# A change to a kernel

A Trainium2 kernel in raw Bass for eight cores. Each change is traced through the code before it is run; then its result is given, and at the end why.

## The inputs

From the reference program:

~~~python
D_MODEL = 1024
BATCH = 16
SEQ = 4096
DEPTH = 1
DEC_BATCH = 8
DEC_SEQ = 16
PAST_LEN = 4096
N_ATT_HEADS = 8
HEAD_DIM = 64
ATT_DIM = N_ATT_HEADS * HEAD_DIM
N_CONV_GROUPS = 8
CONV_DIM = N_CONV_GROUPS * HEAD_DIM
CONV_WIDTH = 3
D_FF = 4 * D_MODEL
Q_BLOCK = 128
NORM_EPS = 1e-6
PROJ_DIM = 3 * ATT_DIM + N_ATT_HEADS + 3 * CONV_DIM
ATT_SCALE = HEAD_DIM ** -0.5
def setup_inputs(seed: int = 0) -> dict:
    key = jax.random.key(seed)
    ks = jax.random.split(key, 24)
    def nrm(k, shape, scale=1.0):
        return jax.random.normal(k, shape, jnp.float32) * scale
    return {
        'x_prompt': nrm(ks[0], (BATCH, SEQ, D_MODEL)),
        'x_sample': nrm(ks[1], (DEC_BATCH, DEC_SEQ, D_MODEL)),
        'cache_k': nrm(ks[2], (DEPTH, DEC_BATCH, PAST_LEN, N_ATT_HEADS, HEAD_DIM)),
        'cache_v': nrm(ks[3], (DEPTH, DEC_BATCH, PAST_LEN, N_ATT_HEADS, HEAD_DIM)),
        'cache_logf': jax.nn.log_sigmoid(3.0 + nrm(ks[4], (DEPTH, DEC_BATCH, PAST_LEN, N_ATT_HEADS))),
        'cache_conv': nrm(ks[5], (DEPTH, DEC_BATCH, CONV_WIDTH - 1, CONV_DIM), 0.5),
        'c_prompt': nrm(ks[6], (BATCH, D_MODEL)),
        'c_sample': nrm(ks[7], (DEC_BATCH, D_MODEL)),
        'w_ada': nrm(ks[8], (DEPTH, D_MODEL, 6 * D_MODEL), 0.2 * D_MODEL ** -0.5),
        'b_ada': nrm(ks[9], (DEPTH, 6 * D_MODEL), 0.01),
        'g_norm1': 1.0 + nrm(ks[10], (DEPTH, D_MODEL), 0.05),
        'g_norm2': 1.0 + nrm(ks[11], (DEPTH, D_MODEL), 0.05),
        'w_in': nrm(ks[12], (DEPTH, D_MODEL, PROJ_DIM), D_MODEL ** -0.5),
        'b_f': 3.0 + nrm(ks[13], (DEPTH, N_ATT_HEADS), 0.5),
        'w_conv': nrm(ks[14], (DEPTH, CONV_WIDTH, CONV_DIM), CONV_WIDTH ** -0.5),
        'g_attn_out': 1.0 + nrm(ks[15], (DEPTH, ATT_DIM), 0.05),
        'g_conv_out': 1.0 + nrm(ks[16], (DEPTH, CONV_DIM), 0.05),
        'w_out': nrm(ks[17], (DEPTH, D_MODEL, D_MODEL), D_MODEL ** -0.5),
        'w_up': nrm(ks[18], (DEPTH, D_MODEL, D_FF), D_MODEL ** -0.5),
        'w_down': nrm(ks[19], (DEPTH, D_FF, D_MODEL), D_FF ** -0.5),
        'w_ada_final': nrm(ks[20], (D_MODEL, 2 * D_MODEL), 0.2 * D_MODEL ** -0.5),
        'b_ada_final': nrm(ks[21], (2 * D_MODEL,), 0.01),
        'g_final': 1.0 + nrm(ks[22], (D_MODEL,), 0.05),
    }
~~~

## The kernel

This version passes the check below. Parts that the changes do not touch are left out, as marked.

~~~python
import contextlib
import numpy as np
import concourse.bass as bass
import concourse.mybir as mybir
from concourse.bass_utils import run_bass_kernel_spmd
F32 = mybir.dt.float32
BF16 = mybir.dt.bfloat16
AF = mybir.ActivationFunctionType
ALU = mybir.AluOpType
D = 1024
NH = 8
HD = 64
ATT = 512
CONV = 512
DFF = 4096
PROJ = 3080
EPS = 1e-6
ATT_SCALE = HD ** -0.5
NCORES = 8
GW = 512
LOOK = 3
PAIR_FILL = 14
OFF_FILL = 9
class Group:
    def __init__(self, idx, si, g, ntok, hist, first, last):
        self.idx, self.si, self.g = idx, si, g
        self.W = min(GW, ntok - g * GW)
        self.ntl = (self.W + 127) // 128
        self.TW = min(128, self.W)
        self.t0 = g * GW
        self.j0 = hist + self.t0 // 128
        self.nk = self.j0 + self.ntl
        self.first, self.last = first, last
        self.sample = hist > 0
        self.steps = [(hl, j) for hl in range(4) for j in range(self.nk)]
# ... lines 36 to 72 left out
class Plan:
    def __init__(self, groups, PT):
        self.groups = groups
        self.bank, self.ordinal, self.before = {}, {}, {}
        self.count = [0] * 8
# ... lines 78 to 82 left out
        NG = len(groups)
        n = ntri = noff = nfac = 0
        for G in groups:
            i = G.idx
            self.step0[i], self.tri0[i], self.off0[i], self.fac0[i] = n, ntri, noff, nfac
# ... lines 88 to 96 left out
        for it in range(-1, NG + 1):
            A = groups[it] if 0 <= it < NG else None
            B = groups[it - 1] if it >= 1 else None
            C = groups[it + 1] if it + 1 < NG else None
# ... lines 101 to 167 left out
    def use(self, key, bank=None, counted=True):
        if bank is None:
            bank = self.ring % 4
            self.ring += 1
        self.bank[key], self.ordinal[key] = bank, self.count[bank]
        self.before[key] = self.latest[bank]
        self.latest[bank] = key
        if counted:
            self.count[bank] += 1
    def block(self, key, last_use):
        self.block_of[key] = len(self.blocks)
        self.blocks.append((key, last_use))
def build_program(cfg):
    S = cfg["S"]
    NSEQ = cfg["NSEQ"]
    PAST = cfg["P"]
    T = cfg["T"]
    PT = PAST // 128
    nc = bass.Bass("TRN2", target_bir_lowering=False)
    def din(name, shape, dt=F32):
        return nc.dram_tensor(name, list(shape), dt, kind="ExternalInput").ap()
    def dout(name, shape, dt=F32):
        return nc.dram_tensor(name, list(shape), dt, kind="ExternalOutput").ap()
    def dscr(name, shape, dt):
        return nc.dram_tensor(name, list(shape), dt, kind="Internal").ap()
# ... lines 193 to 228 left out
    wdn_b = dscr("wdn_b", [DFF, D], BF16)
    groups = []
    def add_groups(s_):
        for g in range(S // GW):
            groups.append(Group(len(groups), s_, g, S, 0, g == 0, g == S // GW - 1))
    add_groups(0)
    groups.append(Group(len(groups), 2, 0, T, PT, True, True))
    for s_ in range(1, NSEQ):
        add_groups(s_)
    NG = len(groups)
    plan = Plan(groups, PT)
    c0_ = 3 * ATT + NH
    in_col = {"q": 0, "k": ATT, "v": 2 * ATT, "b": c0_, "c": c0_ + CONV, "u": c0_ + 2 * CONV}
    def group(it):
        return groups[it] if 0 <= it < NG else None
    def x_rows(G):
        return xs if G.sample else xp[G.si]
    def out_rows(G):
        return (ys, ks, vs, lfs, convs) if G.sample else (yp[G.si], kp[G.si], vp[G.si], lfp[G.si], convp[G.si])
    stack = contextlib.ExitStack()
    def sbuf(name, shape, dt):
        return stack.enter_context(nc.sbuf_tensor(name, list(shape), dt))
    def view(t, off, shape, dt):
        es = 2 if dt == BF16 else 4
        n = int(np.prod(shape[1:]))
        ap = t[:, off // 4:(off + n * es) // 4]
        if dt != F32:
            ap = ap.bitcast(dt)
        if len(shape) == 3:
            ap = ap.rearrange("p (a b) -> p a b", b=shape[2])
        elif len(shape) == 4:
            ap = ap.rearrange("p (a b c) -> p a b c", b=shape[2], c=shape[3])
        return ap
# ... lines 262 to 325 left out
    psum = stack.enter_context(nc.psum_tensor("ps", [128, 8, 512], F32))
    EPSC, SSP, LNP, RSP, SSF, LNF, RSF, SSN, LNN, RSN, STL, STR = 0, 4, 8, 12, 16, 20, 24, 28, 32, 36, 40, 48
    def sem(name):
        return stack.enter_context(nc.semaphore(name))
# ... lines 330 to 335 left out
    d_w = [sem("wring_in%d" % i) for i in range(3)]
    s_silu, s_ce, s_modr, s_mc, s_modc = sem("silu"), sem("c_exp"), sem("modr"), sem("modcol"), sem("modc_made")
    s_arow, d_modd, d_gt1, d_wo, s_fold, d_wob = (sem("A_row"), sem("mod_rows_out"), sem("gt1_in"), sem("wout_in"),
                                                  sem("wout_scaled"), sem("wout_out"))
# ... lines 340 to 362 left out
    s_lcj, s_lc, s_ckT = sem("cache_F_step"), sem("cache_F"), sem("ckT_made")
    ntl0 = [int(v) for v in np.cumsum([0] + [G.ntl for G in groups])]
    tiles_before = [[sum(G.ntl > tl for G in groups[:i]) for tl in range(4)] for i in range(NG + 1)]
    def freed(key):
        k = key[0]
# ... lines 368 to 382 left out
        if k == "v":
            return s_v, ntl0[i] + key[2] + 1
        if k == "S" or k == "SA":
            return s_P, plan.step0[i] + key[2] + 1
        if k == "O":
# ... lines 388 to 392 left out
        if k == "dn":
            return s_dn, 2 * ntl0[i] + key[2] * groups[i].ntl + key[3] + 1
        if k == "st":
            return s_sl, i + 1
        if k == "tp":
            return (s_hPD, s_hPA)[key[2] % 2], 4 * i + 2 * (key[2] // 2) + 2
        if k == "tn":
            return (s_hND, s_hNA)[key[2] % 2], 4 * i + 2 * (key[2] // 2) + 2
        if k == "ot" or k == "ob":
            return s_o, 2 * (2 * ntl0[i] + key[2] * groups[i].ntl + key[3]) + (1 if k == "ot" else 2)
        if k == "u":
            return s_u, 4 * i + key[2] + 1
# ... lines 405 to 413 left out
    def bank(key):
        return psum[:, plan.bank[key], :]
    def claim(e, key):
        old = plan.before[key]
        if old is not None:
            e.wait_ge(*freed(old))
    def written(e, key):
        e.wait_ge(full[plan.bank[key]], plan.ordinal[key] + 1)
    def filled(ins, key):
        ins.then_inc(full[plan.bank[key]], 1)
    def block_in(e, key):
        n = plan.block_of[key]
        if n < 16:
            e.wait_ge(d_wa[n % 3], 16 * (n // 3 + 1))
        else:
            e.wait_ge(d_w[n % 3], 16 * ((n - 16) // 3 + 1))
        return n % 3
    def step_out(e, a):
        G = next(G for G in reversed(groups) if plan.step0[G.idx] <= a)
        i = G.idx
        hl, j = G.steps[a - plan.step0[i]]
        has_off = 1 if G.j0 else 0
        if j == G.nk - 1:
            e.wait_ge(s_pair, 4 * i + hl + 1)
        elif j == G.j0 - 1:
            e.wait_ge(s_off, plan.off0[i] + hl + 1)
        else:
            e.wait_ge(s_back, plan.step0[i] - 4 * i - plan.off0[i] + hl * (G.nk - 1 - has_off) + j + 1 - (has_off if j >= G.j0 else 0))
    def heads_made(i, cc):
        return 4 * sum(not G.sample for G in groups[:i]) + cc + 1
    def pe_program(e):
        def mm(out, lhsT, rhs, start, stop):
            return e.matmul(out, lhsT=lhsT, rhs=rhs, start=start, stop=stop, skip_group_check=True)
        def scores(A, s):
            hl, j = A.steps[s]
            c0 = max(0, j - A.j0) * 128
            TWk = A.TW if j == A.nk - 1 else 128
            ka, kb = ("SA", A.idx, s), ("S", A.idx, s)
            claim(e, ka)
            claim(e, kb)
            mm(bank(ka)[0:TWk, c0:A.W], kT[0:64, hl, j * 128:j * 128 + TWk], qT[0:64, hl, c0:A.W], True, True)
            filled(mm(bank(kb)[0:TWk, c0:A.W], kT[64:128, hl, j * 128:j * 128 + TWk], qT[64:128, hl, c0:A.W], True, True), kb)
        def values(A, s):
# ... lines 457 to 472 left out
            O, L = bank(("O", i, hl)), bank(("L", i, hl))
# ... lines 474 to 516 left out
        def h_transposes(name, G, b):
            key = (name, G.idx, b)
            claim(e, key)
            out = bank(key).bitcast(BF16)
            for cc in range(2):
                for tl in range(G.ntl):
                    ins = e.transpose(out[:, cc * 512 + tl * 128:cc * 512 + tl * 128 + G.TW],
                                      h0[0:G.TW, tl, (2 * b + cc) * 128:(2 * b + cc + 1) * 128], identB[0:G.TW, 0:G.TW])
            filled(ins, key)
        def projection(name, G, s):
            for p in range(4):
                key = (name, G.idx, p)
                claim(e, key)
                for c in range(8):
                    ins = mm(bank(key)[:, 0:G.W], wring[:, s, c, p * 128:(p + 1) * 128], hT[:, c, 0:G.W], c == 0, c == 7)
                filled(ins, key)
        def projection_tile(name, G, s, tl):
            key = (name, G.idx, tl)
            claim(e, key)
            for c in range(8):
                ins = mm(bank(key)[0:G.TW, :], hT[:, c, tl * 128:tl * 128 + G.TW], wring[:, s, c, :], c == 0, c == 7)
            filled(ins, key)
# ... lines 539 to 555 left out
        for it in range(-1, NG + 1):
            A, B, C = group(it), group(it - 1), group(it + 1)
# ... lines 558 to 603 left out
                    e.wait_ge(d_lfc, 16)
                    lf1 = lfc.rearrange("p t h -> p (t h)")
                    claim(e, ("cF",))
                    filled(mm(bank(("cF",))[:, 0:PT * NH], triF[:, :], lf1, True, True), ("cF",))
                    claim(e, ("cG",))
                    filled(mm(bank(("cG",))[:, 0:PT * NH], onesF[:, :], lf1, True, True), ("cG",))
                    for j in range(PT):
                        key = ("ck", j)
                        claim(e, key)
                        e.wait_ge(d_ck[j % 4], 16 * (j // 4 + 1))
                        for p in range(4):
                            ins = e.transpose(bank(key)[:, p * 128:(p + 1) * 128], kst[:, j % 4, p * 128:(p + 1) * 128],
                                              identF[:, :])
                        filled(ins, key)
                key = ("fl", i)
                claim(e, key)
                if i == 0:
                    e.wait_ge(d_wfl, 16)
                e.wait_ge(s_hPD, 4 * i + 4)
                e.wait_ge(s_hPA, 4 * i + 4)
                for tl in range(ntl):
                    for c in range(8):
                        ins = mm(bank(key)[0:TW, tl * NH:(tl + 1) * NH], hT[:, c, tl * 128:tl * 128 + TW], wflb[:, c, :],
                                 c == 0, c == 7)
                filled(ins, key)
                projection("q", C, block_in(e, ("q", i)))
                key = ("cum", i)
                claim(e, key)
                e.wait_ge(s_lf, i + 1)
                lf2 = lfst[:, 0:ntl, :].rearrange("p t h -> p (t h)")
                mm(bank(key)[:, 0:ntl * NH], triF[:, :], lf2, True, True)
                filled(mm(bank(key)[:, 64:64 + ntl * NH], onesF[:, :], lf2, True, True), key)
                projection("u", C, block_in(e, ("u", i)))
                projection("c", C, block_in(e, ("c", i)))
                s = block_in(e, ("k", i))
                for tl in range(ntl):
                    projection_tile("k", C, s, tl)
                s = block_in(e, ("v", i))
                for tl in range(ntl):
                    projection_tile("v", C, s, tl)
                    key = ("kt", i, tl)
                    claim(e, key)
                    e.wait_ge(s_k, ntl0[i] + tl + 1)
                    for p in range(4):
                        ins = e.transpose(bank(key)[:, p * 128:p * 128 + TW], kst[0:TW, tl, p * 128:(p + 1) * 128],
                                          identF[0:TW, 0:TW])
                    filled(ins, key)
            if A is not None:
                TW = A.TW
                e.wait_ge(s_att, 4 * it + 4)
                e.wait_ge(s_z, 4 * it + 4)
                for half in range(2):
                    s = block_in(e, ("o", it, half))
                    for tl in range(A.ntl):
                        for w, key in enumerate((("ot", it, half, tl), ("ob", it, half, tl))):
                            claim(e, key)
                            for c in range(4):
                                ins = mm(bank(key)[0:TW, :], mT[:, 4 * w + c, tl * 128:tl * 128 + TW], wring[:, s, 4 * w + c, :],
                                         c == 0, c == 3)
                            filled(ins, key)
            if C is not None:
                projection("b", C, block_in(e, ("b", C.idx)))
    def act_program(e):
        def ssq(src, G, tl, ss, ln, rs, n, s_sq, s_ln, s_rs):
            TW = G.TW
            e.activation(h0[0:TW, tl, :], src, AF.Square, accum_out=small[0:TW, ss + tl:ss + tl + 1]).then_inc(s_sq, 1)
            e.wait_ge(s_sq, ntl0[G.idx] + tl + 1)
            e.activation(small[0:TW, ln + tl:ln + tl + 1], small[0:TW, ss + tl:ss + tl + 1], AF.Ln, bias=small[0:TW, 0:1],
                         scale=1.0 / n).then_inc(s_ln, 1)
            e.wait_ge(s_ln, ntl0[G.idx] + tl + 1)
            e.activation(small[0:TW, rs + tl:rs + tl + 1], small[0:TW, ln + tl:ln + tl + 1], AF.Exp, scale=-0.5).then_inc(s_rs, 1)
        def modulated(name, G, b, sc, sh, s_h):
            key = (name, G.idx, b)
            written(e, key)
            for cc in range(2):
                c = 2 * b + cc
                e.activation(hT[:, c, 0:G.W], bank(key).bitcast(BF16)[:, cc * 512:cc * 512 + G.W], AF.Identity,
                             bias=modc[:, G.si, sh, c:c + 1], scale=modc[:, G.si, sc, c:c + 1]).then_inc(s_h, 1)
        e.dma_start(out=wo32, in_=w_out.rearrange("(c p) n -> p c n", p=128)).then_inc(d_wo, 16)
        e.wait_ge(d_col, 16 * 13)
        e.activation(ctmp[:, :, :], cT[:, :, :], AF.Exp, scale=-1.0).then_inc(s_ce, 1)
        e.wait_ge(s_eps, 1)
        e.wait_ge(s_modc, 12)
        for it in range(-1, NG + 1):
            A, B, C = group(it), group(it - 1), group(it + 1)
            for kind, s in plan.order[it] if it >= 0 else ():
                if kind == "tn" and s % 2 == 1:
                    modulated("tn", B, s, 2, 3, s_hNA)
                elif kind == "qk":
                    hl, j = A.steps[s]
                    W = A.W
                    a = plan.step0[it] + s
                    c0 = max(0, j - A.j0) * 128
                    TWk = A.TW if j == A.nk - 1 else 128
                    if a >= 4:
                        step_out(e, a - 4)
                    written(e, ("S", it, s))
                    b = plan.bank["SA", it, s]
                    e.activation(Pr[0:TWk, a % 4, :, c0:W], psum[0:TWk, b:b + 2, c0:W], AF.Exp,
                                 scale=ATT_SCALE).then_inc(s_P, 1)
                elif kind == "pv" and A.steps[s][1] == A.nk - 1:
                    hl, W = A.steps[s][0], A.W
                    e.wait_ge(s_pair, 4 * it + hl + 1)
                    if hl > 0:
                        e.wait_ge(s_att, 4 * it + hl)
                    e.activation(rec[:, 0:W], bank(("L", it, hl))[:, 0:W], AF.Ln).then_inc(s_ll, 1)
                    e.wait_ge(s_ll, 4 * it + hl + 1)
                    e.activation(rec[:, 0:W], rec[:, 0:W], AF.Exp, scale=-1.0).then_inc(s_rec, 1)
            if A is not None:
                written(e, ("st", it))
                TW = A.TW
                def by_tile(t, c):
                    return t[0:TW, c:c + 8].rearrange("p (a b) -> p a b", b=4)[:, :, 0:A.ntl]
                e.activation(by_tile(small, STL), by_tile(bank(("st", it)), 0), AF.Ln, bias=small[0:TW, 0:1],
                             scale=1.0 / ATT).then_inc(s_sl, 1)
                e.wait_ge(s_sl, it + 1)
                e.activation(by_tile(small, STR), by_tile(small, STL), AF.Exp, scale=-0.5).then_inc(s_sr, 1)
            if C is not None:
                for tl in range(C.ntl):
                    n = ntl0[C.idx] + tl
                    e.wait_ge(d_xp[n % 2], 16 * (n // 2 + 1))
                    ssq(xin[0:C.TW, n % 2, :], C, tl, SSP, LNP, RSP, D, s_sqP, s_lnP, s_rsP)
                for b in (1, 3):
                    modulated("tp", C, b, 0, 1, s_hPA)
                i, TW, ntl = C.idx, C.TW, C.ntl
                k_dst, v_dst, lf_dst = out_rows(C)[1:4]
                e.wait_ge(s_flx, i + 1)
                e.activation(flx[0:TW, 0:ntl, :], flx[0:TW, 0:ntl, :], AF.Exp, scale=-1.0).then_inc(s_fle, 1)
                e.wait_ge(s_fle, i + 1)
                e.activation(flx[0:TW, 0:ntl, :], flx[0:TW, 0:ntl, :], AF.Ln, bias=1.0).then_inc(s_fll, 1)
            for p in range(4):
                if C is not None:
                    written(e, ("q", C.idx, p))
                    e.copy(qT[:, p, 0:C.W], bank(("q", C.idx, p))[:, 0:C.W]).then_inc(s_q, 1)
                if B is not None and p < B.ntl:
                    e.wait_ge(s_x2, 2 * ntl0[it - 1] + B.ntl + p + 1)
                    ssq(xres[0:B.TW, p, :], B, p, SSF, LNF, RSF, D, s_sqF, s_lnF, s_rsF)
            if C is not None:
                n0 = ntl0[i]
                if i == 0:
                    e.wait_ge(d_modd, 16)
                for cc in range(4):
                    written(e, ("u", i, cc))
                    e.copy(cu[:, cc, 2:2 + C.W], bank(("u", i, cc))[:, 0:C.W]).then_inc(s_u, 1)
                for tl in range(ntl):
                    written(e, ("k", i, tl))
                    e.copy(kst[0:TW, tl, :], bank(("k", i, tl))[0:TW, :]).then_inc(s_k, 1)
                    e.wait_ge(s_k, n0 + tl + 1)
                    e.dma_start(out=k_dst[C.t0 + tl * 128:C.t0 + tl * 128 + TW, :], in_=kst[0:TW, tl, :]).then_inc(d_k, 16)
                for tl in range(ntl):
                    written(e, ("v", i, tl))
                    e.copy(vst[0:TW, tl, :], bank(("v", i, tl))[0:TW, :]).then_inc(s_v, 1)
                    e.wait_ge(s_v, n0 + tl + 1)
                    e.dma_start(out=v_dst[C.t0 + tl * 128:C.t0 + tl * 128 + TW, :], in_=vst[0:TW, tl, :]).then_inc(d_v, 16)
                e.wait_ge(s_lf, i + 1)
                for tl in range(ntl):
                    e.dma_start(out=lf_dst[C.t0 + tl * 128:C.t0 + tl * 128 + TW, :], in_=lfst[0:TW, tl, :]).then_inc(d_lf, 16)
                e.wait_ge(s_kd, n0 + ntl)
                if C.j0 > 0:
                    e.wait_ge(s_ko, plan.off0[i] // 4 + 1)
                e.activation(kfacB[:, 0:C.nk, :], kfac[:, 0:C.nk, :], AF.Exp).then_inc(s_kf, 1)
                e.activation(kfac[:, 0:C.nk, :], kfac[:, 0:C.nk, :], AF.Exp).then_inc(s_kf, 1)
                e.wait_ge(s_dd, n0 + ntl)
                e.activation(dfac[:, 0:ntl, :, 0:ntl], dfac[:, 0:ntl, :, 0:ntl], AF.Exp).then_inc(s_df, 1)
            for p in range(4):
                if A is not None and p < A.ntl:
                    e.wait_ge(s_o, 2 * (2 * ntl0[it] + A.ntl + p) + 2)
                    ssq(xres[0:A.TW, p, :], A, p, SSN, LNN, RSN, D, s_sqN, s_lnN, s_rsN)
    def dve_program(e):
        def down_out(B, half):
            for tl in range(B.ntl):
                m = 2 * ntl0[B.idx] + half * B.ntl + tl
                if m >= 2:
                    e.wait_ge(s_x2, m - 1)
                written(e, ("dn", B.idx, half, tl))
                e.tensor_tensor(tmp[0:B.TW, m % 2, :], bank(("dn", B.idx, half, tl))[0:B.TW, :],
                                modb[0:B.TW, 2, half * 512:half * 512 + 512], ALU.mult).then_inc(s_dn, 1)
        def modulated(name, G, b, sc, sh, s_h):
            key = (name, G.idx, b)
            written(e, key)
            for cc in range(2):
                c = 2 * b + cc
                e.tensor_scalar(hT[:, c, 0:G.W], bank(key).bitcast(BF16)[:, cc * 512:cc * 512 + G.W],
                                modc[:, G.si, sc, c:c + 1], modc[:, G.si, sh, c:c + 1], ALU.mult, ALU.add).then_inc(s_h, 1)
        def first_norm(C):
            for tl in range(C.ntl):
                n = ntl0[C.idx] + tl
                e.wait_ge(s_rsP, n + 1)
                e.tensor_scalar(h0[0:C.TW, tl, :], xin[0:C.TW, n % 2, :], small[0:C.TW, RSP + tl:RSP + tl + 1], None,
                                ALU.mult).then_inc(s_h0P, 1)
            for b in (0, 2):
                modulated("tp", C, b, 0, 1, s_hPD)
        def attended(A, hl):
            e.wait_ge(s_rec, 4 * A.idx + hl + 1)
            e.tensor_tensor(mT[:, hl, 0:A.W], bank(("O", A.idx, hl))[:, 0:A.W], rec[:, 0:A.W], ALU.mult).then_inc(s_att, 1)
        def rescale(A, hl):
            i, W, ntl = A.idx, A.W, A.ntl
            pw = min(W, 128)
            e.wait_ge(s_off, plan.off0[i] + hl + 1)
            for acc in (("O", i, hl), ("L", i, hl)):
                t = bank(acc)[:, 0:W].rearrange("p (t c) -> p t c", c=pw)
                e.tensor_tensor(t, t, cfac[:, hl, 0:ntl].unsqueeze(2).to_broadcast([128, ntl, pw]), ALU.mult).then_inc(s_offs, 1)
        def decay(A, s):
            hl, j = A.steps[s]
            a, t = plan.step0[A.idx] + s, j - A.j0 + 1
            blk = Pr[:, a % 4, :, t * 128:GW].rearrange("p q (i c) -> p q i c", c=128)
            e.wait_ge(s_P, a + 1)
            e.tensor_tensor(blk, blk, dfac[:, t, 2 * hl:2 * hl + 2, t:4].unsqueeze(3).to_broadcast([128, 2, 4 - t, 128]),
                            ALU.mult).then_inc(s_fac, 1)
        def relu(B, f):
            m = 32 * B.idx + f
            if m >= 4:
                e.wait_ge(s_aT, m - 3)
            written(e, ("up", B.idx, f))
            e.tensor_scalar(rbuf[:, m % 4, 0:B.W], bank(("up", B.idx, f))[:, 0:B.W], 0.0, None, ALU.max).then_inc(s_r, 1)
        e.wait_ge(d_col, 16 * 13)
        e.wait_ge(s_ce, 1)
        e.tensor_scalar(ctmp[:, :, :], ctmp[:, :, :], 1.0, None, ALU.add).then_inc(s_silu, 1)
        e.wait_ge(s_silu, 1)
        e.reciprocal(ctmp[:, :, :], ctmp[:, :, :]).then_inc(s_silu, 1)
        e.wait_ge(s_silu, 2)
        e.tensor_tensor(sT[:, :, :], cT[:, :, :], ctmp[:, :, :], ALU.mult).then_inc(s_silu, 1)
        for v in range(16):
            e.wait_ge(d_brow[v % 2], 16 * (v // 2 + 1))
            written(e, ("ada", v))
            e.tensor_tensor(modr[:, v * 512:(v + 1) * 512], bank(("ada", v))[0:4, :], brow[:, v % 2, :],
                            ALU.add).then_inc(s_modr, 1)
        for v in range(8):
            written(e, ("mc", v))
            e.tensor_copy(modcol[:, v, :, :], bank(("mc", v))[:, 0:32].rearrange("p (c s) -> p c s", s=4)).then_inc(s_mc, 1)
        e.wait_ge(s_modr, 16)
        e.scalar_tensor_tensor(modr[:, 7 * D:8 * D], modr[:, 7 * D:8 * D], 1.0, gfrow, ALU.add, ALU.mult).then_inc(s_arow, 1)
        e.wait_ge(s_mc, 8)
        for s_ in range(3):
            for dst, scv, gi in ((0, 1, 0), (2, 4, 1)):
                e.scalar_tensor_tensor(modc[:, s_, dst, :], modcol[:, scv, :, s_], 1.0, gcol[:, gi, :], ALU.add,
                                       ALU.mult).then_inc(s_modc, 1)
            for dst, srcv in ((1, 0), (3, 3)):
                e.tensor_copy(modc[:, s_, dst, :], modcol[:, srcv, :, s_]).then_inc(s_modc, 1)
        e.wait_ge(s_modc, 12)
        e.wait_ge(s_const, 1)
        first_norm(groups[0])
        e.wait_ge(d_gt1, 16 * 3)
        e.wait_ge(d_wo, 16)
        for s_ in range(3):
            for c in range(8):
                e.scalar_tensor_tensor(wob[s_][:, c, :], wo32[:, c, :], gcol[:, 2, c:c + 1], gt1b[s_], ALU.mult,
                                       ALU.mult).then_inc(s_fold, 1)
        for it in range(-1, NG + 1):
            A, B, C = group(it), group(it - 1), group(it + 1)
            if it >= 0:
                waiting = None
                for kind, s in plan.order[it]:
                    if kind == "qk":
                        if s > 0 and A.j0 <= A.steps[s - 1][1] < A.nk - 1:
                            decay(A, s - 1)
                    elif kind == "tn":
                        if s % 2 == 0:
                            modulated("tn", B, s, 2, 3, s_hND)
                    elif kind == "pv":
                        hl, j = A.steps[s]
                        if j == 0 and waiting is not None:
                            attended(A, waiting)
                            waiting = None
                        if j == A.j0 - 1:
                            rescale(A, hl)
                        if j == A.nk - 1:
                            waiting = hl
                    elif s % 8 == 7:
                        relu(B, s // 8)
                        if waiting is not None:
                            attended(A, waiting)
                            waiting = None
                if waiting is not None:
                    attended(A, waiting)
            if B is not None:
                if groups[it - 1].first:
                    e.wait_ge(d_modb, 16 * 3 * (1 + sum(G.first for G in groups[:it - 1])))
                down_out(B, 0)
            if C is not None and it >= 0:
                first_norm(C)
            if B is not None:
                down_out(B, 1)
            if C is not None:
                i, W, TW, ntl, j0, nk = C.idx, C.W, C.TW, C.ntl, C.j0, C.nk
                n0 = ntl0[i]
                if C.sample:
                    written(e, ("cG",))
                    for j in range(PT):
                        if j > 0:
                            e.wait_ge(s_lcj, j)
                        e.tensor_tensor(Eend[:, j + 1, :], bank(("cG",))[:, j * NH:(j + 1) * NH], Eend[:, j, :],
                                        ALU.add).then_inc(s_lc if j == PT - 1 else s_lcj, 1)
                    e.wait_ge(s_lc, 1)
                    written(e, ("cF",))
                    e.tensor_tensor(Ftok[:, 0:PT, :], bank(("cF",))[:, 0:PT * NH].rearrange("p (t h) -> p t h", h=NH),
                                    Eend[:, 0:PT, :], ALU.add).then_inc(s_lc, 1)
                    e.wait_ge(s_lc, 2)
                    for j in range(PT):
                        written(e, ("ck", j))
                        e.tensor_copy(kT[:, :, j * 128:(j + 1) * 128],
                                      bank(("ck", j)).rearrange("p (a t) -> p a t", t=128)).then_inc(s_ckT, 1)
                written(e, ("fl", i))
                for tl in range(ntl):
                    ins = e.tensor_tensor(flx[0:TW, tl, :], bank(("fl", i))[0:TW, tl * NH:(tl + 1) * NH], bfb[0:TW, :], ALU.add)
                ins.then_inc(s_flx, 1)
                if i > 0:
                    e.wait_ge(d_lf, 16 * n0)
                if TW < 128:
                    e.memset(lfst[:, :, :], 0.0).then_inc(s_lfz, 1)
                    e.wait_ge(s_lfz, 1)
                e.wait_ge(s_fll, i + 1)
                e.tensor_scalar(lfst[0:TW, 0:ntl, :], flx[0:TW, 0:ntl, :], -1.0, None, ALU.mult).then_inc(s_lf, 1)
            def final_scaled(tiles):
                for tl in tiles:
                    if B is not None and tl < B.ntl:
                        e.wait_ge(s_rsF, ntl0[it - 1] + tl + 1)
                        e.scalar_tensor_tensor(xres[0:B.TW, tl, :], xres[0:B.TW, tl, :], small[0:B.TW, RSF + tl:RSF + tl + 1],
                                               modb[0:B.TW, 0, :], ALU.mult, ALU.mult).then_inc(s_ym, 1)
            final_scaled((0,))
            if C is not None:
                written(e, ("cum", i))
                for tl in range(ntl):
                    j = j0 + tl
                    if tl > 0:
                        e.wait_ge(s_fc, n0 + tl)
                    e.tensor_tensor(Ftok[:, j, :], bank(("cum", i))[:, tl * NH:(tl + 1) * NH], Eend[:, j, :],
                                    ALU.add).then_inc(s_ft, 1)
                    e.tensor_tensor(Eend[:, j + 1, :], bank(("cum", i))[:, 64 + tl * NH:64 + (tl + 1) * NH], Eend[:, j, :],
                                    ALU.add).then_inc(s_fc, 1)
                    e.wait_ge(s_ft, n0 + tl + 1)
                    e.wait_ge(s_fc, n0 + tl + 1)
                    e.tensor_tensor(kfac[:, j, :], Eend[:, j + 1, :], Ftok[:, j, :], ALU.subtract).then_inc(s_kd, 1)
                if j0 > 0:
                    e.tensor_tensor(kfac[:, 0:j0, :], Eend[:, j0:j0 + 1, :].to_broadcast([128, j0, NH]), Ftok[:, 0:j0, :],
                                    ALU.subtract).then_inc(s_ko, 1)
                for t in range(ntl):
                    e.tensor_tensor(dfac[:, t, :, 0:ntl], Eend[:, j0 + 1:j0 + 1 + ntl, :].rearrange("p i h -> p h i"),
                                    Eend[:, j0 + t, :].unsqueeze(2).to_broadcast([128, NH, ntl]), ALU.subtract).then_inc(s_dd, 1)
            final_scaled((1, 2, 3))
            if C is not None:
                for cc in range(4):
                    e.wait_ge(s_u, 4 * i + cc + 1)
                    written(e, ("c", i, cc))
                    e.tensor_tensor(cu[:, cc, 2:2 + W], bank(("c", i, cc))[:, 0:W], cu[:, cc, 2:2 + W], ALU.mult).then_inc(s_cu, 1)
                if C.sample:
                    e.wait_ge(d_cconv, 16 * 8)
                for cc in range(4):
                    e.wait_ge(s_cu, 4 * i + cc + 1)
                    if not C.sample:
                        e.wait_ge(s_cu0, heads_made(i, cc))
                    e.tensor_scalar(ycv[:, cc, 0:W], cu[:, cc, 0:W], wcv[:, cc, 0:1], None, ALU.mult).then_inc(s_y1, 1)
                for cc in range(4):
                    e.wait_ge(s_y1, 4 * i + cc + 1)
                    e.scalar_tensor_tensor(ycv[:, cc, 0:W], cu[:, cc, 1:1 + W], wcv[:, cc, 1:2], ycv[:, cc, 0:W], ALU.mult,
                                           ALU.add).then_inc(s_y2, 1)
                for cc in range(4):
                    e.wait_ge(s_y2, 4 * i + cc + 1)
                    e.scalar_tensor_tensor(ycv[:, cc, 0:W], cu[:, cc, 2:2 + W], wcv[:, cc, 2:3], ycv[:, cc, 0:W], ALU.mult,
                                           ALU.add).then_inc(s_y3, 1)
                for tl in range(ntl):
                    j = j0 + tl
                    written(e, ("kt", i, tl))
                    e.tensor_copy(kT[:, :, j * 128:j * 128 + TW],
# ... lines 968 to 998 left out
    def pool_program(e):
        def cast(dst, src, c0, n, sem_):
            e.dma_start(out=dst[:, c0:c0 + n], in_=src[:, c0:c0 + n]).then_inc(sem_, 16)
        def x2_sums(B, half):
            for tl in range(B.ntl):
                m = 2 * ntl0[B.idx] + half * B.ntl + tl
                e.wait_ge(s_dn, m + 1)
                x2 = xres[0:B.TW, tl, half * 512:half * 512 + 512]
                e.tensor_tensor(x2, x2, tmp[0:B.TW, m % 2, :], ALU.add).then_inc(s_x2, 1)
        def scaled_values(A, s):
            hl, j = A.steps[s]
            a = plan.step0[A.idx] + s
            TWk = A.TW if j == A.nk - 1 else 128
            if a >= 4:
                step_out(e, a - 4)
            e.tensor_tensor(Vs[0:TWk, a % 4, :].rearrange("p (q d) -> p q d", d=64),
                            Vr[0:TWk, j, hl * 128:hl * 128 + 128].rearrange("p (q d) -> p q d", d=64),
                            kfac[0:TWk, j, 2 * hl:2 * hl + 2].unsqueeze(2).to_broadcast([TWk, 2, 64]),
                            ALU.mult).then_inc(s_Vs, 1)
        def masked(A, s):
            hl, j = A.steps[s]
            a, c0 = plan.step0[A.idx] + s, (j - A.j0) * 128
            TWk = A.TW if j == A.nk - 1 else 128
            e.wait_ge(s_P, a + 1)
            blk = Pr[0:TWk, a % 4, :, c0:c0 + A.TW]
            e.tensor_tensor(blk, blk, triB[0:TWk, 0:A.TW].unsqueeze(1).to_broadcast([TWk, 2, A.TW]), ALU.mult).then_inc(s_tri, 1)
        def att_squares(A, hl):
            e.wait_ge(s_att, 4 * A.idx + hl + 1)
            e.tensor_tensor(sqa[:, hl, 0:A.W], mT[:, hl, 0:A.W], mT[:, hl, 0:A.W], ALU.mult).then_inc(s_sqa, 1)
# ... lines 1028 to 1051 left out
        for it in range(-1, NG + 1):
            A, B, C = group(it), group(it - 1), group(it + 1)
# ... lines 1054 to 1086 left out
            if C is not None and C.sample:
                e.wait_ge(s_pair, 4 * (it + 1))
                for q in range(4):
                    r = PT // 4
                    e.dma_start(out=Vr[:, q * r:(q + 1) * r, :],
                                in_=cv[q * r * 128:(q + 1) * r * 128, :].rearrange("(t p) n -> p t n", p=128)).then_inc(d_cvb, 16)
            def final_shifted(tiles):
                for tl in tiles:
                    if B is not None and tl < B.ntl:
                        e.wait_ge(s_ym, ntl0[it - 1] + tl + 1)
                        y = xres[0:B.TW, tl, :]
                        e.tensor_tensor(y, y, modb[0:B.TW, 1, :], ALU.add).then_inc(s_y, 1)
            if B is not None:
                x2_sums(B, 0)
                x2_sums(B, 1)
            final_shifted((0,))
            if C is not None:
                i, W, TW = C.idx, C.W, C.TW
                if not C.sample:
                    e.wait_ge(s_u, 4 * i + 1)
                    for cc in range(4):
                        if C.first:
                            e.memset(cu[:, cc, 0:2], 0.0).then_inc(s_cu0, 1)
                        else:
                            e.wait_ge(s_ch, 4 * (i - 1) + cc + 1)
                            e.tensor_copy(cu[:, cc, 0:2], chist[:, cc, :]).then_inc(s_cu0, 1)
            final_shifted((1, 2, 3))
            if C is not None:
                if C.first and i > 0:
                    e.wait_ge(d_cv, 16 * 8 * sum(G.last for G in groups[:i]))
                for cc in range(4):
                    e.wait_ge(s_cu, 4 * i + cc + 1)
                    if not C.sample:
                        e.wait_ge(s_cu0, heads_made(i, cc))
                    e.tensor_copy(chist[:, cc, :], cu[:, cc, W:W + 2]).then_inc(s_ch, 1)
                if i == 0:
                    e.wait_ge(d_wob, 16 * 3)
                for tl in range(C.ntl):
                    e.wait_ge(s_v, ntl0[i] + tl + 1)
                    e.tensor_copy(Vr[0:TW, C.j0 + tl, :], vst[0:TW, tl, :]).then_inc(s_Vr, 1)
                for cc in range(4):
                    e.wait_ge(s_z, 4 * i + cc + 1)
                    e.tensor_tensor(sqc[:, cc, 0:W], mT[:, 4 + cc, 0:W], mT[:, 4 + cc, 0:W], ALU.mult).then_inc(s_sqc, 1)
    def sp_program(e):
        def col(dst, src):
            e.dma_start(out=dst, in_=src.rearrange("(c p) -> p c", p=128), allow_slow_non_contiguous=True).then_inc(d_col, 16)
        def block(key, src):
            n = plan.block_of[key]
            old = plan.blocks[n - 3][1]
            if old[0] == "dnr":
                if old[3] < 3:
                    e.wait_ge(s_dnr, 6 * old[1] + 3 * old[2] + old[3] + 1)
                else:
                    written(e, ("dn", old[1], old[2], groups[old[1]].ntl - 1))
            else:
                written(e, old)
            e.dma_start(out=wring[:, n % 3, :, :], in_=src.rearrange("(c p) n -> p c n", p=128)).then_inc(d_w[n % 3], 16)
        def load_x(it, C, tl):
            n = ntl0[C.idx] + tl
            if n >= 2:
                e.wait_ge(s_h0P, n - 1)
            if it >= 0 and tl == 0:
                e.wait_ge(s_pair, 4 * (it + 1))
            rows = x_rows(C)
            e.dma_start(out=xin[0:C.TW, n % 2, :], in_=rows[C.t0 + tl * 128:C.t0 + tl * 128 + C.TW, :]).then_inc(d_xp[n % 2], 16)
        def load_x_again(A, half, tl):
            m = 2 * ntl0[A.idx] + half * A.ntl + tl
            if m >= 4:
                e.wait_ge(s_o, 2 * (m - 4) + 1)
            e.dma_start(out=xrs[0:A.TW, m % 4, :],
                        in_=x_rows(A)[A.t0 + tl * 128:A.t0 + tl * 128 + A.TW, half * 512:half * 512 + 512]).then_inc(d_xr[m % 4], 16)
        def load_mod_rows(si):
            for dst, v in ((0, 7), (1, 6), (2, 5)):
                e.dma_start(out=modb[:, dst, :], in_=modd[si, v * D:(v + 1) * D].partition_broadcast(128)).then_inc(d_modb, 16)
        def conv_out(G):
            e.wait_ge(s_ch, 4 * G.idx + 4)
            conv_dst = out_rows(G)[4]
            for j_ in range(2):
                for cc in range(4):
                    e.dma_start(out=conv_dst[j_, cc * 128:(cc + 1) * 128].rearrange("(p o) -> p o", o=1),
                                in_=chist[:, cc, j_:j_ + 1], allow_slow_non_contiguous=True).then_inc(d_cv, 16)
        col(gcol[:, 0, :], g1)
        col(gcol[:, 1, :], g2)
        col(gcol[:, 2, 0:4], g_att)
        col(gcol[:, 2, 4:8], g_conv)
        for j_ in range(3):
            col(wcv[:, :, j_], w_conv[j_])
        e.dma_start(out=bfb[:, :], in_=b_f.partition_broadcast(128)).then_inc(d_col, 16)
        for s_ in range(4):
            col(cT[:, :, s_], cvec[s_])
        e.dma_start(out=gfrow, in_=g_f.partition_broadcast(4)).then_inc(d_col, 16)
        load_x(-1, groups[0], 0)
        load_x(-1, groups[0], 1)
        for v in range(16):
            src = b_ada[v * 512:(v + 1) * 512] if v < 12 else b_adaf[(v - 12) * 512:(v - 11) * 512]
            if v >= 2:
                e.wait_ge(s_modr, v - 1)
            e.dma_start(out=brow[:, v % 2, :], in_=src.partition_broadcast(4)).then_inc(d_brow[v % 2], 16)
        load_x(-1, groups[0], 2)
        load_x(-1, groups[0], 3)
        e.wait_ge(s_arow, 1)
        e.dma_start(out=modd[:, :], in_=modr).then_inc(d_modd, 16)
        e.wait_ge(d_modd, 16)
        for s_ in range(3):
            e.dma_start(out=gt1b[s_], in_=modd[s_, 2 * D:3 * D].partition_broadcast(128)).then_inc(d_gt1, 16)
        load_mod_rows(groups[0].si)
        for s_ in range(3):
            e.wait_ge(s_fold, 8 * (s_ + 1))
            e.dma_start(out=wout_b[s_].rearrange("(c p) n -> p c n", p=128), in_=wob[s_]).then_inc(d_wob, 16)
        for it in range(-1, NG + 1):
            A, B, C = group(it), group(it - 1), group(it + 1)
            if B is not None:
                for b in range(8):
                    if it == 1 and b % 4 == 0:
                        e.wait_ge(d_cup[b // 4], 16)
                    block(("up", it - 1, b), wup_b[:, b * 512:(b + 1) * 512])
                    if b == 1 and A is not None and A.last:
                        conv_out(A)
            def dn(half, oc):
                if B is not None:
                    if it == 1 and oc == 0:
                        e.wait_ge(d_cdn[half], 16)
                    block(("dn", it - 1, half, oc), wdn_b[oc * 1024:(oc + 1) * 1024, half * 512:(half + 1) * 512])
            def x_tiles(tiles):
                if C is not None and it >= 0:
                    for tl in tiles:
                        if tl < C.ntl:
                            load_x(it, C, tl)
            for oc in range(4):
                dn(0, oc)
            x_tiles((0, 1))
            for oc in range(3):
                dn(1, oc)
            x_tiles((2, 3))
            dn(1, 3)
            if C is not None and C.sample:
                written(e, ("dn", it - 1, 1, B.ntl - 1))
                e.dma_start(out=lfc, in_=clf.rearrange("(t p) h -> p t h", p=128)).then_inc(d_lfc, 16)
                for j in range(PT):
                    if j >= 4:
                        written(e, ("ck", j - 4))
                    e.dma_start(out=kst[:, j % 4, :], in_=ck[j * 128:(j + 1) * 128, :]).then_inc(d_ck[j % 4], 16)
            def in_block(name):
                if it == -1:
                    e.wait_ge(d_cin[name], 16)
                block((name, C.idx), win_b[:, in_col[name]:in_col[name] + 512])
            if C is not None:
                in_block("q")
                in_block("u")
            if A is not None:
                if C is not None:
                    e.wait_ge(s_h0P, ntl0[C.idx + 1])
                else:
                    e.wait_ge(s_pair, 4 * (it + 1))
                for tl in range(A.ntl):
                    load_x_again(A, 0, tl)
            if C is not None:
                in_block("c")
                if C.sample:
                    written(e, ("u", C.idx, 3))
                    for j_ in range(2):
                        for cc in range(4):
                            e.dma_start(out=cu[:, cc, j_:j_ + 1], in_=cconv[j_, cc * 128:(cc + 1) * 128].rearrange("(p o) -> p o", o=1),
                                        allow_slow_non_contiguous=True).then_inc(d_cconv, 16)
                in_block("k")
            def y_out(tiles):
                for tl in tiles:
                    if B is not None and tl < B.ntl:
                        e.wait_ge(s_y, ntl0[it - 1] + tl + 1)
                        e.dma_start(out=out_rows(B)[0][B.t0 + tl * 128:B.t0 + tl * 128 + B.TW, :],
                                    in_=xres[0:B.TW, tl, :]).then_inc(d_y[tl], 16)
            y_out((0, 1))
            if C is not None:
                in_block("v")
            y_out((2, 3))
            if B is not None and A is not None and A.first:
                load_mod_rows(A.si)
            if A is not None:
                if it == 0:
                    e.wait_ge(d_wob, 16 * 3)
                block(("o", it, 0), wout_b[A.si, :, 0:512])
                block(("o", it, 1), wout_b[A.si, :, 512:1024])
# ... lines 1269 to 1277 left out
        for tl in range(4):
# ... lines 1279 to 1281 left out
        def _(e):
            pe_program(e)
        @block.scalar
        def _(e):
            act_program(e)
        @block.vector
        def _(e):
            dve_program(e)
        @block.gpsimd
        def _(e):
            pool_program(e)
        @block.sync
        def _(e):
            sp_program(e)
# ... lines 1296 to 1298 left out
def make_in_map(inp, core, cfg):
    NSEQ = cfg["NSEQ"]
# ... lines 1301 to 1320 left out
_CFG = dict(S=4096, NSEQ=2, P=4096, T=16, SAMPLE=True)
def kernel(**inputs):
# ... lines 1323 to 1328 left out
    S, T = cfg["S"], cfg["T"]
# ... lines 1330 to 1343 left out
~~~

## The check

Each version is built for the chip and then run in the instruction-level simulator with its race detector on. The run must end, and the outputs must be finite and agree with the reference within bounds. A version can fail by a data race, a semaphore race, a deadlock, NaN or inf, wrong values, a read of memory that it has not written, or a refusal by the build. The simulator fills memory that was never written with NaN and refuses most reads of bytes that still belong to an earlier tile.

## Change 1, to the kernel above

~~~diff
--- before.py
+++ after.py
@@ -683,7 +683,6 @@
         e.wait_ge(d_col, 16 * 13)
         e.activation(ctmp[:, :, :], cT[:, :, :], AF.Exp, scale=-1.0).then_inc(s_ce, 1)
         e.wait_ge(s_eps, 1)
-        e.wait_ge(s_modc, 12)
         for it in range(-1, NG + 1):
             A, B, C = group(it), group(it - 1), group(it + 1)
             for kind, s in plan.order[it] if it >= 0 else ():
@@ -723,6 +722,8 @@
                     n = ntl0[C.idx] + tl
                     e.wait_ge(d_xp[n % 2], 16 * (n // 2 + 1))
                     ssq(xin[0:C.TW, n % 2, :], C, tl, SSP, LNP, RSP, D, s_sqP, s_lnP, s_rsP)
+                if C.idx == 0:
+                    e.wait_ge(s_modc, 12)
                 for b in (1, 3):
                     modulated("tp", C, b, 0, 1, s_hPA)
                 i, TW, ntl = C.idx, C.TW, C.ntl
@@ -785,12 +786,13 @@
                 c = 2 * b + cc
                 e.tensor_scalar(hT[:, c, 0:G.W], bank(key).bitcast(BF16)[:, cc * 512:cc * 512 + G.W],
                                 modc[:, G.si, sc, c:c + 1], modc[:, G.si, sh, c:c + 1], ALU.mult, ALU.add).then_inc(s_h, 1)
-        def first_norm(C):
-            for tl in range(C.ntl):
+        def first_norm(C, tiles):
+            for tl in tiles:
                 n = ntl0[C.idx] + tl
                 e.wait_ge(s_rsP, n + 1)
                 e.tensor_scalar(h0[0:C.TW, tl, :], xin[0:C.TW, n % 2, :], small[0:C.TW, RSP + tl:RSP + tl + 1], None,
                                 ALU.mult).then_inc(s_h0P, 1)
+        def first_modulated(C):
             for b in (0, 2):
                 modulated("tp", C, b, 0, 1, s_hPD)
         def attended(A, hl):
@@ -828,6 +830,8 @@
             written(e, ("ada", v))
             e.tensor_tensor(modr[:, v * 512:(v + 1) * 512], bank(("ada", v))[0:4, :], brow[:, v % 2, :],
                             ALU.add).then_inc(s_modr, 1)
+            if v == 7 or v == 13:
+                first_norm(groups[0], (0, 1) if v == 7 else (2, 3))
         for v in range(8):
             written(e, ("mc", v))
             e.tensor_copy(modcol[:, v, :, :], bank(("mc", v))[:, 0:32].rearrange("p (c s) -> p c s", s=4)).then_inc(s_mc, 1)
@@ -842,7 +846,7 @@
                 e.tensor_copy(modc[:, s_, dst, :], modcol[:, srcv, :, s_]).then_inc(s_modc, 1)
         e.wait_ge(s_modc, 12)
         e.wait_ge(s_const, 1)
-        first_norm(groups[0])
+        first_modulated(groups[0])
         e.wait_ge(d_gt1, 16 * 3)
         e.wait_ge(d_wo, 16)
         for s_ in range(3):
@@ -881,7 +885,8 @@
                     e.wait_ge(d_modb, 16 * 3 * (1 + sum(G.first for G in groups[:it - 1])))
                 down_out(B, 0)
             if C is not None and it >= 0:
-                first_norm(C)
+                first_norm(C, range(C.ntl))
+                first_modulated(C)
             if B is not None:
                 down_out(B, 1)
             if C is not None:
@@ -1179,11 +1184,12 @@
         load_x(-1, groups[0], 1)
         for v in range(16):
             src = b_ada[v * 512:(v + 1) * 512] if v < 12 else b_adaf[(v - 12) * 512:(v - 11) * 512]
+            if v == 12:
+                load_x(-1, groups[0], 2)
+                load_x(-1, groups[0], 3)
             if v >= 2:
                 e.wait_ge(s_modr, v - 1)
             e.dma_start(out=brow[:, v % 2, :], in_=src.partition_broadcast(4)).then_inc(d_brow[v % 2], 16)
-        load_x(-1, groups[0], 2)
-        load_x(-1, groups[0], 3)
         e.wait_ge(s_arow, 1)
         e.dma_start(out=modd[:, :], in_=modr).then_inc(d_modd, 16)
         e.wait_ge(d_modd, 16)
~~~

### Trace

1. The diff, hunk by hunk.
 - ACT prologue: `e.wait_ge(s_modc, 12)` leaves the place before the main loop.
 - ACT, C branch: the same wait returns for `C.idx == 0`, after the four `ssq` calls and before `modulated("tp", C, b, ...)` for b = 1, 3.
 - DVE: `first_norm` splits into a tile part (h0, xin, small RSP, `s_rsP`, `s_h0P`) and `first_modulated` (bank tp, modc, hT, `s_hPD`).
 - DVE ada loop: tiles 0, 1 after v = 7 and tiles 2, 3 after v = 13.
 - DVE, after `s_const`: only `first_modulated(groups[0])` remains.
 - DVE main loop: both halves are called in sequence.
 - SP: `load_x` for tiles 2, 3 moves from after the brow loop to its v = 12 trip.

2. Can ACT read modc too early? The readers are `bias=modc[:, G.si, sh, c:c + 1], scale=modc[...]` in `modulated`. For group 0 the moved wait stands directly before b = 1. The "tn" calls occur under `plan.order[it] if it >= 0`, after the it = -1 trip that holds the wait. DVE makes 3 × (2 + 2) = 12 increments of `s_modc`, so 12 is the full count. Later groups come after that wait in the same instruction stream. The modc reads are covered.

3. What does an early `ssq` read? It reads xin behind `d_xp[n % 2] >= 16 * (n // 2 + 1)`, and the EPS column small[:, 0:1] behind `s_eps` 1, which stays in front of the loop. SS, LN and RS columns are written by ACT itself, each with its own wait: `s_sq`, then `s_ln`. Values for tile 0: `s_sqP` 1, `s_lnP` 1, `s_rsP` 1; for tile 3 all are 4. No input depends on modc.

4. h0 between ACT and DVE: Square writes h0[tl] as scrap, and DVE overwrites the same rows. DVE waits `s_rsP, n + 1`; the Exp that raises it follows a wait on `s_ln`, whose Ln follows a wait on `s_sq`. Square has therefore completed. Tile 1's Square writes other rows than DVE's tile 0. The write pair is ordered.

5. xin slots by hand. Tiles 0 and 1 load at the start into slots 0 and 1, taking d_xp[0] and d_xp[1] to 16. At v = 12, `load_x(-1, groups[0], 2)` has n = 2 and waits `s_h0P` 1; n = 3 waits `s_h0P` 2. Those increments follow DVE's read of slots 0 and 1, and ACT's Square read came before that through `s_rsP`. Slot reuse is safe, and each d_xp then reaches 32. ACT waits 32 for n = 2, 3. The second load on a d_xp semaphore cannot start before the first count of 16 was consumed, so partial DMA increments cannot satisfy a wait wrongly, the hazard the Trainium skill's DMA page describes for two transfers in flight on one semaphore.

6. Does the interleaving close a cycle? SP at v = 12 waits for `s_h0P` 2, which DVE raises after its v = 7 add. That needs brow 0..7, issued on trips before 12. It also needs ada 0..7 and `s_rsP` 2, where ACT needs only tiles 0, 1, `d_col`, and `s_eps`. After that DVE performs v = 8..13. Brow 12 waits `s_modr` 11 and brow 13 waits 12, reached at v = 10 and 11. At v = 13 DVE waits `s_rsP` 4, fed by tiles 2, 3, which SP issued before brow 12. ACT's `s_modc` wait stands after all four `ssq`, so DVE's `s_rsP` 4 does not wait on modc. Had the wait stayed in the prologue, DVE at v = 7 would have waited on its own later work; the move removes that.

7. Does PE enter the cycle? It fills ada banks and waits on the previous occupant through `claim`; a free ada bank is signalled by DVE's adds. While DVE stalls at v = 7 or 13, PE only pauses. DVE's stall depends on ACT and SP, not on a later PE result. The remaining link is the producer of `s_eps`, in left-out Pool lines. If Pool raised it only after work needing DVE's v = 8 add or a later one, a cycle would arise; the printed lines show no such dependency.

8. Could h0 share bytes with setup buffers still in use? Its declaration is left out. The previous code gives bounds: ACT issued Square right after `s_modc` 12, without waiting for `d_modd`, while the modr-to-modd DMA could still be reading; and `wo32` was loaded at the start and read after h0 was written. Those two cannot share h0 in a race-free version. For gfrow, modcol and brow, the old `s_modc` wait would have hidden sharing, so the printed lines do not settle them. ACT's later `d_modd` wait sits before the `cu` copies, which suggests modr's region lies in buffers used there.

9. `s_const`: did an `s_h0P` wait elsewhere inherit it? Formerly every `s_h0P` increment followed DVE's `s_const` wait, so a PE wait on `s_h0P` also implied that identB was ready. The route through DVE's `s_const` wait is now gone for group 0's tiles. PE's transposes read `identB[0:G.TW, 0:G.TW]`; whether PE has its own `s_const` wait is in left-out lines. PE also needs triF and identF. First-group DVE normalization itself reads only xin and small, none of which `s_const` covered for ACT before.

10. DVE neighbours and legality. The tile operation lies between adds on modr and shares no bytes seen; `scalar_tensor_tensor` on modr still waits `s_modr` 16. Operands are unchanged: fp32 xin, bf16 h0, a [P, 1] scalar. `first_modulated` waits `written(tp)`, behind `s_modc` 12. Main-loop callers execute tiles and then b = 0, 2, exactly the earlier sequence, with `range(C.ntl)` also correct for the sample's one tile. Group 0 has W = 512, so tiles (0, 1) and (2, 3) are all four and `s_h0P` ends at 4.

11. Weighing. The counts, slot reuse and moved waits are consistent. The riskiest printed access is the early h0 write on DVE, closed by `e.wait_ge(s_rsP, n + 1)`; the xin reload is closed by `e.wait_ge(s_h0P, n - 1)`. Residual risks, in order, are a possibly lost transitive order for identB, hidden sharing of h0, and the place of `s_eps`, all in left-out lines. The forecast is a pass.

Verdict before the run: it passes the check (chance of passing: 73 in 100).

### Result

The version passed the check. It also gave the right result on a Trainium2 chip.

## Why change 1 passed

A near version deadlocked:

~~~text
DeadlockException: Deadlock detected!
simulate(): machine quiescent with 5 timeline(s) still parked — deadlock:
  Core 0: DVE waits for ACT, ACT waits for SP, SP waits for DVE.
  Core 0: DVE is stuck at I-38188 (EventSemaphore, just before kernel.py:793): xP_rstd (Sem151) is 2 and must be >= 3. ACT I-31499 (Activation, kernel.py:674) would add 1, but comes 5 instructions after I-31494, where ACT is stuck; 62 more instructions would add to it.
[cut]
~~~

From that version to this one:

~~~diff
--- before.py
+++ after.py
@@ -787,6 +787,6 @@
                 e.tensor_scalar(hT[:, c, 0:G.W], bank(key).bitcast(BF16)[:, cc * 512:cc * 512 + G.W],
                                 modc[:, G.si, sc, c:c + 1], modc[:, G.si, sh, c:c + 1], ALU.mult, ALU.add).then_inc(s_h, 1)
-        def first_norm(C):
-            for tl in range(C.ntl):
+        def first_norm(C, tiles):
+            for tl in tiles:
                 n = ntl0[C.idx] + tl
                 e.wait_ge(s_rsP, n + 1)
@@ -831,6 +831,6 @@
             e.tensor_tensor(modr[:, v * 512:(v + 1) * 512], bank(("ada", v))[0:4, :], brow[:, v % 2, :],
                             ALU.add).then_inc(s_modr, 1)
-            if v == 11:
-                first_norm(groups[0])
+            if v == 7 or v == 13:
+                first_norm(groups[0], (0, 1) if v == 7 else (2, 3))
         for v in range(8):
             written(e, ("mc", v))
@@ -886,5 +886,5 @@
                 down_out(B, 0)
             if C is not None and it >= 0:
-                first_norm(C)
+                first_norm(C, range(C.ntl))
                 first_modulated(C)
             if B is not None:
@@ -1185,9 +1185,10 @@
         for v in range(16):
             src = b_ada[v * 512:(v + 1) * 512] if v < 12 else b_adaf[(v - 12) * 512:(v - 11) * 512]
+            if v == 12:
+                load_x(-1, groups[0], 2)
+                load_x(-1, groups[0], 3)
             if v >= 2:
                 e.wait_ge(s_modr, v - 1)
             e.dma_start(out=brow[:, v % 2, :], in_=src.partition_broadcast(4)).then_inc(d_brow[v % 2], 16)
-        load_x(-1, groups[0], 2)
-        load_x(-1, groups[0], 3)
         e.wait_ge(s_arow, 1)
         e.dma_start(out=modd[:, :], in_=modr).then_inc(d_modd, 16)
~~~

The change could most easily have broken in a wait cycle among DVE, ACT and SP during the setup. Slots of `xin` are `n % 2`, so `load_x` for tile 2 waits `s_h0P` 1 and for tile 3 waits `s_h0P` 2, both raised by DVE in `first_norm`. ACT cannot raise `s_rsP` to 3 before tile 2 is loaded.

The near version called `first_norm(groups[0])` for all four tiles at `if v == 11:`, with the two loads after the whole brow loop. SP at v = 14 waits `s_modr` 13, and DVE, parked after its v = 11 add, has raised only 12. SP therefore never reached the loads. The message gives the rest: DVE needs `xP_rstd` 3 and has 2, and DVE waits for ACT, ACT for SP, SP for DVE. The cut message does not name SP's wait, but the code leaves no other: with `s_modr` at 12 every brow wait up to v = 13 passes, and v = 14 is the first that does not.

In the passing version `if v == 12:` issues both loads before brow 12. They need `s_h0P` 2, given after v = 7, and the second call comes after v = 13, for which brow 13 needs only `s_modr` 12. The rule comes from the code: an in-order engine must reach the increment that another engine awaits before any wait of its own that needs that other engine to go on. The passing run shows that no such cycle is left.

The trace in hindsight. The forecast was right. Step 6 decided it: brow 12 needs `s_modr` 11, brow 13 needs 12, and both loads precede them; recounted, these hold. Step 8 is partly false at "while the modr-to-modd DMA could still be reading". In the old code SP issued that DMA after `load_x` for tiles 2 and 3, which wait `s_h0P` 1 and 2, so the Squares of tiles 0 and 1 had finished before the DMA began; only those of tiles 2 and 3 could overlap it. Its conclusion about modr survives: shared bytes would have been overwritten before the DMA read them (tiles 0 and 1) or raced with it (tiles 2 and 3). Steps 7, 8 and 9 rested partly on left-out lines for `s_eps`, h0's bytes and identB; the race-checked pass settles them for this version in the simulator, and the chip run gave the right result.

To carry over. When setup work that consumes a two-slot ring moves into another engine's loop, run both loops by hand and check that each reload is issued before the loading engine's first wait that needs the consumer to go past its new stall.
